# A change to a kernel

A Trainium2 kernel in raw Bass. Each change is traced through the code before it is run; then its result is given, and at the end why.

## The inputs

From the reference program:

~~~python
D_MODEL = 1024
BATCH = 1
SEQ = 128
DEPTH = 2
DEC_BATCH = 1
DEC_SEQ = 512
PAST_LEN = 128
GRID_W = 64
HEAD_DIM = 64
Q_BLOCK = 128
EPS = 1e-6
ROPE_THETA = 10000.0
MIX_WIDTH = D_MODEL
N_EVEN = (DEPTH + 1) // 2
N_ODD = DEPTH // 2
POOL_WINDOWS = (2, 4, 8, 16)
POOL_GROUPS = len(POOL_WINDOWS)
POOL_WIDTH = MIX_WIDTH // 4
POOL_GW = POOL_WIDTH // POOL_GROUPS
B_HEADS = (MIX_WIDTH - POOL_WIDTH) // HEAD_DIM
B_KV = B_HEADS // 3
EVEN_SIZES = (POOL_WIDTH, B_HEADS * HEAD_DIM, B_KV * HEAD_DIM, B_KV * HEAD_DIM)
C_HEADS = MIX_WIDTH // 2 // HEAD_DIM
C_KV = C_HEADS // 4
C_WINDOW = 128
D_HEADS = MIX_WIDTH // 2 // HEAD_DIM
NA_ROWS = 8
NA_COLS = 16
ODD_SIZES = (C_HEADS * HEAD_DIM, C_KV * HEAD_DIM, C_KV * HEAD_DIM,
             D_HEADS * HEAD_DIM, D_HEADS * HEAD_DIM, D_HEADS * HEAD_DIM)
D_FF = 2816
CONV_W = 3
kernel_name = 'hybrid_diffusion_prefix_trunk_step'
~~~

The reference program's inputs, by name, type and shape:

~~~text
x_prompt: float32 [1, 128, 1024]
x_sample: float32 [1, 512, 1024]
cache_b_k: float32 [1, 1, 128, 4, 64]
cache_b_v: float32 [1, 1, 128, 4, 64]
cache_c_k: float32 [1, 1, 128, 2, 64]
cache_c_v: float32 [1, 1, 128, 2, 64]
cache_d_k: float32 [1, 1, 128, 8, 64]
cache_d_v: float32 [1, 1, 128, 8, 64]
c: float32 [1, 1024]
c_ctx: float32 [1024]
w_mod: float32 [2, 1024, 6144]
b_mod: float32 [2, 6144]
g_mix_pre: float32 [2, 1024]
g_mix_post: float32 [2, 1024]
g_ffn_pre: float32 [2, 1024]
g_ffn_post: float32 [2, 1024]
w_in_even: float32 [1, 1024, 1536]
w_pool: float32 [1, 4, 64, 64]
pool_scale: float32 [1, 256]
g_q_b: float32 [1, 64]
g_k_b: float32 [1, 64]
w_in_odd: float32 [1, 1024, 2304]
sink_c: float32 [1, 8]
rpb_d: float32 [1, 8, 15, 31]
w_mix_out: float32 [2, 1024, 1024]
w_ffn_in: float32 [2, 1024, 5632]
w_ffn_conv: float32 [2, 3, 5632]
w_ffn_out: float32 [2, 2816, 1024]
~~~

## The kernel

This version passes the check below. Parts that the changes do not touch are left out, as marked.

~~~python
from contextlib import ExitStack
import concourse.bass as bass
from concourse import mybir
from concourse.alu_op_type import AluOpType as ALU
F32 = mybir.dt.float32
F32R = mybir.dt.float32r
ACT = mybir.ActivationFunctionType
AX = mybir.AxisListType
P = 128
D = 1024
KD = D // P
NS = 512
NP = 128
NT = NS + NP
HT = NT // 2
DH = 64
SCALE = DH ** -0.5
BIG = 3e38
EPS = 1e-6
# ... lines 20 to 28 left out
CTX0, PR0 = NS, NS + NP
# ... lines 30 to 43 left out
        self.kind, self.it, self.pair, self.t, self.half = kind, it, pair, t, half
# ... lines 45 to 51 left out
        self.lo = NS - P * len(self.tiles)
        self.q0 = P * t
        self.rows = slice(DH * half, DH * half + DH)
# ... lines 55 to 58 left out
        self.head = 2 * it + pair + 4 * half if kind == "C" else 4 * it + 2 * pair + half
# ... lines 60 to 64 left out
    for pairs in PAIRS:
        units = []
        for kind, it, i in pairs:
# ... lines 68 to 77 left out
def program(nc, a, o):
    with ExitStack() as ctx:
# ... lines 80 to 89 left out
        def sem(name):
            return ctx.enter_context(nc.semaphore(name))
# ... lines 92 to 104 left out
        cos = sb("cos", [P, NS])
        sin = sb("sin", [P, NS])
        maskc = sb("maskc", [P, 7 * P])
        pb4 = sb("pb4", [P, NT])
        wpool = sb("wpool", [P, 2, P])
        hsel = sb("hsel", [P, 8, 16])
        spare = sb("spare", [P, P])
        maskd = sb("maskd", [P, 64])
        ident = sb("ident", [P, P])
        onesd = sb("onesd", [P, P])
# ... lines 115 to 125 left out
        gqk = small[:, 2:4]
# ... lines 127 to 142 left out
        kh = over("kh", [P, 3, 6 * P], F32R)
# ... lines 144 to 151 left out
        qk = over("qk", [P, 13, 6 * P])
# ... lines 153 to 155 left out
        v0 = over("v0", [P, 6, 2 * P])
        cwide0 = over("cwide0", [P, 2, 1024])
        ring0 = [over(f"ring0_{b}", [P, 1024])[:, :] for b in range(2)]
# ... lines 159 to 161 left out
        yf = y[:, :, :].rearrange("p k n -> p (k n)")
        def ring(base, n, width, where=work):
            return [where[:, base + i * width:base + (i + 1) * width] for i in range(n)]
# ... lines 165 to 174 left out
        icnt = ring(4 * AW, 2, NT)
        erow = ring(0, 4, RPB)
        pts = work[:, 3968:5248].rearrange("p (s n) -> p s n", s=2)
# ... lines 178 to 189 stand in the diff
        bankB = [ps[:, 1, 0:HT], ps[:, 3, 0:HT]]
        latent = [ps[:, 0, :], ps[:, 2, :]]
        context = [ps[:, 1, 0:NP], ps[:, 3, 0:NP]]
        turned = [ps[:, 4, :], ps[:, 6, :]]
        turned_ctx = [ps[:, 5, 0:NP], ps[:, 7, 0:NP]]
# ... lines 195 to 202 stand in the diff
        s_unit = sem("unit_multiplied")
        s_fa = sem("first_half_read")
        s_fb = sem("second_half_read")
        s_const = sem("constants_loaded")
        s_ctx = sem("cached_context_loaded")
# ... lines 208 to 216 left out
        s_mused = sem("mod_chunk_summed")
# ... lines 218 to 233 left out
        s_tu = sem("normed_used")
        s_hh = sem("h_hi")
# ... lines 236 to 247 stand in the diff
        s_fro = sem("rope_done")
        s_small = sem("q_gain_and_sink_signed")
        s_zero = sem("zero_column_ready")
        s_kh = sem("k_hi")
        s_kl = sem("k_lo")
# ... lines 253 to 266 left out
        s_pf = sem("pool_out_scaled")
# ... lines 268 to 279 left out
        s_out = sem("new_kv_stored")
        s_outx = sem("x_stored")
        block = ctx.enter_context(nc.Block())
# ... lines 283 to 289 stand in the diff
        n_const = len(CONSTS)
        def chunk(t, k):
            return t[:, bass.ds(k, 1), :].rearrange("p a n -> p (a n)")
        def part(t, k, f, n):
            return t[:, bass.ds(k, 1), f:f + n].rearrange("p a n -> p (a n)")
# ... lines 295 to 305 left out
        def _(sp):
            w8, w11 = a["w8"], a["w11"]
# ... lines 308 to 314 left out
            sp.dma_start(x[:, :, :].rearrange("p k n -> p (k n)"), a["x"]).then_inc(s_x, 16)
            with sp.Fori(1, 4) as it:
                for s in range(4):
                    sp.wait_ge(s_mlo, 4 * it + s - 3)
                    sp.dma_start(mraw[s], a["wmod"][bass.ds(4 * it + s, 1)].rearrange("a p n -> (a p) n")
                                 ).then_inc(s_mraw[s], 16)
            sp.dma_start(cwide0[:, :, :].rearrange("p a n -> p (a n)"), a["cwide"]).then_inc(s_cwide, 16)
            def wide(n, s, src, idx, kk):
                sp.wait_ge(s_lo, n - 1)
                load(src[bass.ds(idx, 1)], s, kk * P)
            def chunk_in(m, b, ring):
                sp.dma_start(ring[b], a["wmodt"][bass.ds(m, 1)].rearrange("a p n -> (a p) n")).then_inc(s_mch[b], 16)
            for b in range(2):
# ... lines 328 to 338 stand in the diff
            sp.dma_start(cwide1[:, :, :].rearrange("p a n -> p (a n)"), a["cwide"]).then_inc(s_cwide, 16)
            sp.wait_ge(s_mused, 12)
            for b in range(2):
                chunk_in(12 + b, b, ring0)
            with sp.Fori(0, 3) as p:
                for s in range(2):
                    wide(2 * p + (16 + s), s, w8, 2 * p + (16 + s), 8)
                    sp.wait_ge(s_mused, 4 * p + (2 * s + 14))
# ... lines 347 to 350 left out
            sp.wait_ge(s_t, 24)
# ... lines 352 to 355 left out
            def half(pairs, n0, w0, m0, d0, ffl):
# ... lines 357 to 408 left out
        def _(act):
            def hi(s, kk, pair):
                act.wait_ge(s_raw[s], 16 * pair + 16)
                act.wait_ge(s_unit, 2 * pair + (s + 1))
                nc.scalar.activation(whi[:, s, 0:kk * P], raw[:, s, 0:kk * P], ACT.Copy).then_inc(s_hi, 1)
# ... lines 414 to 500 left out
            def unit_pair(pair, dsts, k2=KD, scale=1.0):
                for s in range(2):
                    act.wait_ge(s_unit, 2 * pair + (s + 3))
                    hi(s, k2, pair + 1)
                    copy_a(dsts[s], s, scale)
            def value_pair(pair, v, col):
                act.wait_ge(s_unit, 2 * pair + 4)
                for s in range(2):
                    hi(s, KD, pair + 1)
# ... lines 510 to 527 stand in the diff
                negm = stat8[:, 1, q:q + 1]
                act.wait_ge(s_neg, j + 1)
                if job.kind == "C":
                    act.nop(nofuse=True)
                    nc.scalar.activation(sinks[:, job.unit - 30, half:half + 1], sink[:, job.head:job.head + 1], ACT.Exp,
                                         bias=negm, scale=-1.0).then_inc(s_es, 1)
                probs = pb[j % 4][:, job.lo:NT]
                nc.scalar.activation(probs, probs, ACT.Exp, bias=negm, scale=-1.0,
                                     accum_out=sums[:, job.unit, half:half + 1]).then_inc(s_p, 1)
            def copy_turned(job):
                if not job.prompt:
# ... lines 539 to 541 left out
                    nc.scalar.activation(pts[:, job.half, job.lo:NS], turned_probs[job.half][:, job.lo:NS],
                                         ACT.Copy).then_inc(s_pta, 1)
            def attention(layer):
                for unit in UNITS_OF[layer]:
                    for job in unit:
# ... lines 547 to 561 stand in the diff
                for f, src in ((0, turned[c]), (NS, turned_ctx[c])):
                    n = NS if f == 0 else NP
                    nc.scalar.activation(y[:, c, f:f + n], src, ACT.Copy, scale=pscale[:, c:c + 1]).then_inc(s_pf, 1)
            attention(0)
            act.wait_ge(s_pf, 4)
            def mix_in_hi(layer):
                act.wait_ge(s_oe, (30, 70)[layer])
                for c in range(KD):
                    nc.scalar.activation(hh[:, c, :], y[:, c, :], ACT.Copy).then_inc(s_oth, 1)
                load_sqrt()
            mix_in_hi(0)
            def y_phase(phase, norm, copies, squares):
                u0, n = UNITS[phase]
                def f(h, s, u):
                    if copies:
                        copy_a(part(y, 2 * h + s, 0, HT), s)
                    if squares:
                        act.wait_ge(s_fa, u + 3)
                        act.wait_ge(s_fb, u + 3)
                        square(2 * h + s, norm, chunk(y, 2 * h + s), s)
                run(phase, f)
            def ffn_half(layer, half):
                phase = (layer, f"fin{half}")
                u0 = UNITS[phase][0]
                f0 = 22 * layer + FH * half
                def f(h, s, u):
                    fp = h + f0
                    act.wait_ge(s_cv, 2 * h + (2 * f0 + s + 1))
                    copy_a(ub[s][:, 1:1 + HT], s)
                    act.wait_ge(s_fa, u + 3)
                    act.wait_ge(s_fb, u + 3)
                    if s == 0:
                        act.wait_ge(s_sg, fp + 1)
                    act.wait_ge(s_ffm, fp + 1)
                    nc.scalar.activation(cb[s], ub[s][:, 1:1 + CW], ACT.Copy,
                                         scale=wconv[:, bass.ds(2 * h + (2 * f0 + s), 1), 1]).then_inc(s_c1, 1)
                    if s == 1:
                        act.wait_ge(s_cv, 2 * h + (2 * f0 + 3))
                        nc.scalar.activation(sg, cb[0], ACT.Silu).then_inc(s_sg, 1)
                        act.wait_ge(s_ffm, fp + 2)
                        nc.scalar.activation(ffh[:, bass.ds(h, 1), :].rearrange("p a n -> p (a n)"), fft,
                                             ACT.Copy).then_inc(s_ffh, 1)
                run(phase, f)
# ... lines 605 to 651 left out
        def _(dve):
            V = nc.vector
            def lo(s, kk, u):
                dve.wait_ge(s_hi, u + 1)
                V.tensor_tensor(wlo[:, s, 0:kk * P], raw[:, s, 0:kk * P], whi[:, s, 0:kk * P].bitcast(F32),
                                ALU.subtract).then_inc(s_lo, 1)
            def mod_chunk(m, b, n, ring, cwide, product):
                dve.wait_ge(s_mch[b], 16 * n)
                dve.wait_ge(s_mused, m)
                for st, out in ((0, product), (1, ring[b])):
                    last = V.scalar_tensor_tensor(out=out, in0=ring[b], scalar=1.0, in1=cwide[:, st, :], op0=ALU.mult,
                                                  op1=ALU.mult, accum_out=mod[:, st, bass.ds(m + 16, 1)])
                last.then_inc(s_mused, 1)
# ... lines 665 to 693 left out
            def copy_b(dsts, s, scale=None):
                f = 0
                for dst in dsts:
                    n = HT if len(dsts) == 1 else (NS - HT, NP)[f > 0]
                    if scale is None:
                        last = V.tensor_copy(dst, bankB[s][:, f:f + n])
                    else:
                        last = V.tensor_scalar(dst, bankB[s][:, f:f + n], scale, None, ALU.mult)
                    f += n
                last.then_inc(s_fb, 1)
            def unit_pair(pair, dsts, k2=KD, after=None, scale=None):
                for s in range(2):
                    dve.wait_ge(s_unit, 2 * pair + (s + 3))
                    copy_b(dsts[s], s, scale)
                    lo(s, k2, 2 * pair + (s + 2))
                    if after is not None:
                        after(pair, s)
            def reciprocal(n):
                dve.wait_ge(s_std, n + 1)
                V.reciprocal(std[:, 0:5], std[:, 0:5]).then_inc(s_rec, 1)
# ... lines 714 to 768 left out
            V.tensor_scalar(gqk[:, 0:1], gqk[:, 0:1], -SCALE, None, ALU.mult).then_inc(s_small, 1)
            V.tensor_scalar(sink, sink, -1.0, None, ALU.mult).then_inc(s_small, 1)
            V.memset(spare[:, 0:1], 0.0).then_inc(s_zero, 1)
            for st in range(2):
                V.tensor_tensor(mod[:, st, 0:16], ps[:, 4, 0:32].rearrange("p (c s) -> p s c", s=2)[:, st, :],
                                bmod[:, 0:16], ALU.add).then_inc(s_modb, 1)
            dve.wait_ge(s_modb, 2)
            for st in range(2):
                V.scalar_tensor_tensor(out=coef[:, 0, st, 0, :], in0=mod_col(0, 1, st), scalar=1.0, in1=gains[:, 0, 0, :],
                                       op0=ALU.add, op1=ALU.mult).then_inc(s_coef, 1)
            pre_norm(0, 0)
            def value_pair(pair, v, col):
                dve.wait_ge(s_unit, 2 * pair + 4)
                V.tensor_copy(v[:, 2:4, bass.ds(col, 2 * P)], ps[:, 1, :].rearrange("p (t n) -> p t n", t=2))
                V.tensor_copy(v[:, 5, bass.ds(col, 2 * P)], ps[:, 2, 0:2 * P]).then_inc(s_fb, 2)
# ... lines 784 to 793 stand in the diff
                    copy_b((apad[s][:, PAD + HT:PAD + NS], apad[s][:, AP0:AP0 + NP]), s)
# ... lines 795 to 846 stand in the diff
                                           in1=maskc[:, m0:m0 + NT - job.lo], scale=1.0,
                                           scalar=sink[:, job.head:job.head + 1], op0=ALU.add, op1=ALU.min,
                                           accum_out=negm).then_inc(s_neg, 1)
                    return
                elif not job.prompt:
                    e = 2 * job.pair + job.half
                    r0 = (7 - 2 * job.t) * 64
                    dve.wait_ge(s_e, 4 * job.it + e + 1)
                    V.tensor_tensor_reduce(out=sbuf[:, 0:NS], in0=scores_of(job, 0, NS), in1=erow[e][:, r0:r0 + NS],
                                           scale=1.0, scalar=BIG, op0=ALU.add, op1=ALU.min,
                                           accum_out=stat8[:, 0, q:q + 1]).then_inc(s_mx, 1)
# ... lines 858 to 864 stand in the diff
                dve.wait_ge(s_pt, b.index + 1)
                if a.unit:
                    dve.wait_ge(s_o, a.unit)
                V.tensor_copy(pts[:, :, NS:NT], ps[:, 5, 0:2 * NP].rearrange("p (h n) -> p h n", h=2)).then_inc(s_ptb, 1)
            def invert(unit):
# ... lines 870 to 872 left out
                if a.kind == "C":
                    V.tensor_tensor(own, own, sinks[:, a.unit - 30, :], ALU.add).then_inc(s_den, 1)
                    dve.wait_ge(s_den, a.unit - 30 + 1)
                V.reciprocal(own, own).then_inc(s_rinv, 1)
# ... lines 877 to 895 left out
            def prepare_attention(n, slots):
                for i, (slot_, chunk_) in enumerate(slots):
                    dve.wait_ge(s_kh, 2 * n + i + 1)
# ... lines 899 to 905 stand in the diff
                def low(c):
# ... lines 907 to 911 left out
            def y_phase(phase, add, mods=None):
                u0, n = UNITS[phase]
                if mods is not None:
                    mods(0, -1)
                if add:
                    dve.wait_ge(s_fa, u0 + 2)
                    dve.wait_ge(s_fb, u0 + 2)
                def f(h, s, u, split):
                    if add:
                        ya = part(y, 2 * h + s, 0, HT)
                        yb = part(y, 2 * h + s, HT, HT)
                        V.tensor_tensor(ya, bankA[s], ya, ALU.add).then_inc(s_fa, 1)
                        V.tensor_tensor(yb, bankB[s], yb, ALU.add).then_inc(s_fb, 1)
                    else:
                        copy_b([part(y, 2 * h + s, HT, HT)], s)
                    split()
                def after(h, s):
                    if not (isinstance(h, int) and 2 * h + s == n - 1):
                        mods(2 * h, s)
                run(phase, f, after if mods is not None else None)
            def ffn_half(layer, half, mods=None):
                f0 = 22 * layer + FH * half
                def after(h, s):
                    if s == 1:
                        mods(h)
                def f(h, s, u, split):
                    fp = h + f0
                    cu = 2 * h + (2 * f0 + s)
                    dve.wait_ge(s_cv, cu + 1)
                    copy_b([ub[s][:, 1 + HT:1 + NS], ub[s][:, UP0:UP0 + NP]], s)
                    split()
                    dve.wait_ge(s_c1, cu + 1)
                    V.scalar_tensor_tensor(out=cb[s], in0=ub[s][:, 0:CW], scalar=wconv[:, bass.ds(cu, 1), 0], in1=cb[s],
                                           op0=ALU.mult, op1=ALU.add).then_inc(s_c2, 1)
                    dve.wait_ge(s_c2, cu + 1)
                    V.scalar_tensor_tensor(out=cb[s], in0=ub[s][:, 2:UW], scalar=wconv[:, bass.ds(cu, 1), 2], in1=cb[s],
                                           op0=ALU.mult, op1=ALU.add).then_inc(s_cv, 1)
                    if s == 1:
                        dve.wait_ge(s_cv, cu + 3)
                        dve.wait_ge(s_sg, fp + 2)
                        dve.wait_ge(s_ffl, fp + 1)
                        V.tensor_tensor(fft[:, 0:NS], sg[:, 0:NS], cb[1][:, 0:NS], ALU.mult)
                        V.tensor_tensor(fft[:, NS:NT], sg[:, CP0:CW], cb[1][:, CP0:CW], ALU.mult).then_inc(s_ffm, 1)
                        dve.wait_ge(s_ffh, fp + 1)
                        V.tensor_tensor(chunk(ffl, h), fft, chunk(ffh, h).bitcast(F32), ALU.subtract).then_inc(s_ffl, 1)
# ... lines 957 to 963 stand in the diff
                def f(i, s):
                    for b in range(2):
                        mod_chunk(2 * i + (2 * s + m0 + 2 + b), b, i + (s + 1 + (n0, n1)[b]), ring1, cwide1, product1)
                return f
            def ffn(layer):
# ... lines 969 to 972 left out
                dve.wait_ge(s_uzero, 6 * (layer + 1))
# ... lines 974 to 983 stand in the diff
                    ffn_half(1, 0)
                    y_phase((1, "fout0"), False)
                    ffn_half(1, 1)
# ... lines 987 to 992 left out
            ffn(0)
# ... lines 994 to 1004 stand in the diff
                          scale=scale)
# ... lines 1006 to 1012 stand in the diff
                qk_pair(h, 8)
            dve.wait_ge(s_unit, 2 * p1 + 12 + 3)
            copy_b((qk[:, 12, HT:NS], qk[:, 12, PR0:PR0 + NP]), 0)
            lo(0, KD, 2 * p1 + 14)
# ... lines 1017 to 1025 stand in the diff
            prepare_attention(1, ((2, 12),))
            attention(1)
# ... lines 1028 to 1031 left out
            ffn(1)
            post_norm(1, 3)
# ... lines 1034 to 1044 stand in the diff
                G.tensor_tensor(kl[:, slot_, :], chunk(qk, chunk_), kh[:, slot_, :].bitcast(F32),
                                ALU.subtract).then_inc(s_stage, 1)
# ... lines 1047 to 1053 stand in the diff
                    pool.wait_ge(s_stage, before)
                    stage_k(i, 2 * it + 8 + i, before)
# ... lines 1056 to 1058 left out
                for f, src, w in pieces:
                    G.tensor_copy(qh[:, i, f:f + w], qk[:, qc, src:src + w]).then_inc(s_stage, 1)
                pool.wait_ge(s_stage, before + 2)
                pool.nop(nofuse=True)
                for f, src, w in pieces:
                    G.tensor_tensor(ql[:, i, f:f + w], qk[:, qc, src:src + w], qh[:, i, f:f + w].bitcast(F32),
                                    ALU.subtract).then_inc(s_stage, 1)
# ... lines 1066 to 1072 stand in the diff
            for c in range(2):
                pool.dma_start(icnt[c], a["icnt"][c]).then_inc(s_icnt, 16)
# ... lines 1075 to 1080 left out
            for c in range(2):
                pool.wait_ge(s_fa, c + 3)
                pool.wait_ge(s_fb, c + 3)
# ... lines 1084 to 1092 left out
                for f, src, n in ((0, PAD, NS), (NS, AP0, NP)):
                    for rows, t in ((slice(0, 64), t0), (slice(64, P), t1)):
                        step(G.tensor_tensor(icnt[c][rows, f:f + n], t[rows, src:src + n], icnt[c][rows, f:f + n],
                                             ALU.mult))
# ... lines 1097 to 1105 stand in the diff
                    stage("B", it, i, JOBS * (2 * it + i - 1) if it else 0)
            pool.wait_ge(s_stage, 24)
            pool.wait_ge(s_unit, UNITS[(1, "in")][0] + 2)
            pool.dma_start(qk[:, 8:13, CTX0:PR0], a["kctx1"]).then_inc(s_ctx1, 16)
            pool.dma_start(v1[:, 4, :], a["vctx1"]).then_inc(s_ctx1, 16)
            pool.wait_ge(s_hl, 24 + 2)
            def load_bias(e, head):
                pool.dma_start(erow[e], a["rpb"][head]).then_inc(s_eload[e], 16)
            def mask_bias(e, n):
                pool.wait_ge(s_eload[e], 16 * n)
                r = erow[e].rearrange("p (r c) -> p r c", c=64)
                G.tensor_tensor(r, maskd[:, :].unsqueeze(1).to_broadcast([P, 15, 64]), r,
                                ALU.subtract).then_inc(s_e, 1)
# ... lines 1119 to 1127 stand in the diff
                stage("C", 0, i, 0)
            for e in range(4):
# ... lines 1130 to 1143 left out
        def _(pe):
            T = nc.tensor
# ... lines 1146 to 1148 left out
            def unit(s, u, kk, hi, lo):
# ... lines 1150 to 1152 left out
                for k in range(kk):
                    for n, (w, h) in enumerate(((whi, hi), (whi, lo), (wlo, hi))):
                        st, sp_ = k == 0 and n == 0, k == kk - 1 and n == 2
                        T.matmul(bankA[s], slot(w, s, k), h[:, k, 0:HT], start=st, stop=sp_)
                        last = T.matmul(bankB[s], slot(w, s, k), h[:, k, HT:NT], start=st, stop=sp_)
                last.then_inc(s_unit, 1)
            def first_down(u, f0):
# ... lines 1160 to 1162 left out
                for k in range(FH):
                    pe.wait_ge(s_ffl, f0 + k + 2)
                    for n, (w, h) in enumerate(((whi, ffh), (whi, ffl), (wlo, ffh))):
                        st, sp_ = k == 0 and n == 0, k == FH - 1 and n == 2
                        T.matmul(bankA[0], slot(w, 0, k), h[:, k, 0:HT], start=st, stop=sp_)
                        last = T.matmul(bankB[0], slot(w, 0, k), h[:, k, HT:NT], start=st, stop=sp_)
                last.then_inc(s_unit, 1)
            def unit_v(s, u):
                pe.wait_ge(s_lo, u + 1)
                pe.wait_ge(s_fa, u + 1)
                pe.wait_ge(s_fb, u + 1)
                for t in range(5):
                    out = latent[s][:, t * P:(t + 1) * P] if t < 4 else context[s]
                    for k in range(KD):
                        for n, (w, h) in enumerate(((whi, hh), (whi, hl), (wlo, hh))):
# ... lines 1178 to 1184 stand in the diff
                for t in range(5):
                    out = ps[:, t // 2, t % 2 * 2 * P:(t % 2 + 1) * 2 * P].rearrange("p (a n) -> p a n", a=2)
                    for k in range(KD):
# ... lines 1188 to 1193 stand in the diff
            def stat(n, k, s):
                first, last = (k == 0, k == KD - 1) if isinstance(k, int) else (False, False)
# ... lines 1196 to 1211 left out
            def mod_turn(n, b):
                pe.wait_ge(s_mrow, n + 1)
                for j in range(4):
                    last = T.matmul(ps[:, 4, bass.ds(8 * n + 2 * j, 2)], mrow[b][:, j * P:(j + 1) * P],
                                    sel[:, :], start=True, stop=True)
                last.then_inc(s_mt, 1)
            def mod_blocks(h, first=False):
                for b in range(2):
                    for s in range(4):
                        pe.wait_ge(s_mlo, 8 * h + (4 * b + s + 1))
                        for kk in range(2):
# ... lines 1223 to 1225 left out
                            last = T.matmul(ps[0:4, 5 + b, :], cst[:, k, :], ml[:, s % 2, kk * 512:(kk + 1) * 512],
# ... lines 1227 to 1243 left out
            def pair_chunk(k):
                for s in range(2):
                    for n, (w, h) in enumerate(((whi, hh), (whi, hl), (wlo, hh))):
                        st, sp_ = k == 0 and n == 0, k == KD - 1 and n == 2
                        T.matmul(bankA[s], slot(w, s, k), h[:, k, 0:HT], start=st, stop=sp_)
                        last = T.matmul(bankB[s], slot(w, s, k), h[:, k, HT:NT], start=st, stop=sp_)
                    if k == KD - 1:
                        last.then_inc(s_unit, 1)
            def first_pair(u0, hl0):
                pe.wait_ge(s_lo, u0 + 2)
                pe.wait_ge(s_fa, u0 + 2)
                pe.wait_ge(s_fb, u0 + 2)
                for k in range(KD):
                    pe.wait_ge(s_hl, hl0 + k + 3)
# ... lines 1258 to 1276 stand in the diff
                    pe.wait_ge(s_stage, a.staged)
                if a.index:
# ... lines 1279 to 1289 left out
            def turn_probs(job):
                j, half = job.index, job.half
# ... lines 1292 to 1300 left out
            def sum_values(unit, v):
# ... lines 1302 to 1313 left out
                for job in unit:
                    inverse = sums[:, job.unit, job.half:job.half + 1].to_broadcast([P, DH])
                    last = T.matmul(values_bank[job.rows, P:2 * P], inverse, ident[:, :], start=True, stop=True)
                last.then_inc(s_o, 1)
            def attention(layer, v):
# ... lines 1319 to 1324 stand in the diff
                    if i + 2 < len(units):
# ... lines 1326 to 1336 stand in the diff
                pe.wait_ge(s_lo, u0 + 2)
                pe.wait_ge(s_fa, u0 + 2)
                pe.wait_ge(s_fb, u0 + 2)
# ... lines 1340 to 1404 left out
def kernel(x_prompt, x_sample, cache_b_k, cache_b_v, cache_c_k, cache_c_v, cache_d_k, cache_d_v,
# ... lines 1406 to 1420 left out
    def feature_major(t):
        return t.T.reshape(-1, P, t.shape[0]).transpose(1, 0, 2)
    def cols(vec):
        return vec.reshape(-1, P).T
# ... lines 1425 to 1431 stand in the diff
    qc = qc.reshape(D, 8, DH)[:, [0, 4, 1, 5, 2, 6, 3, 7]].reshape(D, 512)
    odd = np.concatenate([qc, qd, kd, kc, vc, vd], axis=1)
# ... lines 1434 to 1437 left out
    w8, w11, conv = [], [], []
    for layer, w_in in ((0, even), (1, odd)):
# ... lines 1440 to 1454 left out
    before, after, zero = np.where(j >= i, 0.0, -low), np.where(j <= i, 0.0, -low), np.zeros((P, P))
# ... lines 1456 to 1460 left out
    for g, win in enumerate((2, 4, 8, 16)):
        for f, n in ((0, NS), (NS, NP)):
            tt = np.arange(n)
            cnt = np.clip(tt - win // 2 + win, 0, n) - np.clip(tt - win // 2, 0, n)
# ... lines 1465 to 1471 stand in the diff
    row = 1 + np.arange(15)[None, :, None] - (qp // 64)[:, None, None]
    off = np.arange(64)[None, None, :] - (qp % 64)[:, None, None] + 15 + 48
# ... lines 1474 to 1485 left out
    arrays = {
# ... lines 1487 to 1493 left out
        "cvec": np.stack([cols(c[0]), cols(c_ctx)], axis=2).reshape(P, 2 * KD),
        "gains": gains_in, "small": small_in, "wpool": wp, "wconv": np.concatenate(conv, axis=1),
# ... lines 1496 to 1502 stand in the diff
    nc = bacc.Bacc("TRN2", target_bir_lowering=False, num_devices=1)
    ins = {n: nc.dram_tensor(f"in_{n}", t.shape, F32, kind="ExternalInput").ap() for n, t in arrays.items()}
# ... lines 1505 to 1510 left out
    k0, v0 = token_major(r["out_k0"]), r["out_v0"]
# ... lines 1512 to 1516 left out
~~~

## The check

Each version is built for the chip and then run in the instruction-level simulator with its race detector on. The run must end, and the outputs must be finite and agree with the reference within bounds. A version can fail by a data race, a semaphore race, a deadlock, NaN or inf, wrong values, a read of memory that it has not written, or a refusal by the build. The simulator fills memory that was never written with NaN and refuses most reads of bytes that still belong to an earlier tile. The race detector takes semaphore waits and drains, with what follows from them, as order. Queue order serves between TensorE's matmuls and transposes, except in the row-tile case below; on another engine it does not order a compute instruction's write after an earlier compute instruction's read, whatever the distance. It also counts as data races, when nothing orders them, two engines on one PSUM bank and 32-partition quadrant, reads included; two matmuls from different row tiles of one tiling mode into one bank and quadrant; and two Pool instructions in which different Q7 cores both read or both write the same 16 partitions, the cores being counted from each operand's start partition. A wait on an engine's compute instruction covers its earlier compute instructions. Most reads of SBUF or PSUM bytes last written under another tensor's name are refused, padding included.

## Change 1, to the kernel above

~~~diff
--- before.py
+++ after.py
@@ -178,12 +178,9 @@
         product0 = work[:, 4096:5120]
         ring1 = [work[:, 2572:2572 + 1024], work[:, 3968:3968 + 1024]]
         mrow = [yf[0:4, i * 512:(i + 1) * 512] for i in range(2)]
-        fsh, ft1, ft2 = (ring(1024 * i, 2, NS, yf) for i in range(3))
-        fqn = ring(3072, 2, NS, yf)
         qkf = qk[:, :, :].rearrange("p k n -> p (k n)")
-        fback = qkf[0:16, 6144:6144 + 8 * P]
-        fstd = qkf[0:16, 7168:7168 + NT]
-        frec = qkf[0:16, 7808:7808 + NT]
+        rope_temps = [(ring(6144, 2, NS, qkf), ring(7168, 2, NS, qkf)), (ring(0, 2, NS, yf), ring(1024, 2, NS, yf))]
+        hst = spare[:, 16:96].rearrange("p (t n) -> p t n", n=16)
         ps = ctx.enter_context(nc.psum_tensor("ps", [P, 8, 512], F32))
         psf = ps[:, :, :].rearrange("p b n -> p (b n)")
         bankA = [ps[:, 0, 0:HT], ps[:, 2, 0:HT]]
@@ -195,8 +192,7 @@
         statA, statB = ps[:, 5, 0:HT], ps[:, 6, 0:HT]
         token_sums = psf[:, 3072:3072 + NT].rearrange("p (t n) -> p t n", n=P)
         inverse_rows = psf[:, 2048:2048 + NT]
-        hrecA = [ps[:, 5, 0:HT], ps[:, 3, 0:HT]]
-        hrecB = [ps[:, 6, 0:HT], ps[:, 4, 0:HT]]
+        key_inverse = [psf[:, 3072:3072 + NT], psf[:, 2048:2048 + NT]]
         s_raw = [sem("weights_loaded_0"), sem("weights_loaded_1")]
         s_hi = sem("weights_hi")
         s_lo = sem("weights_lo")
@@ -236,12 +232,11 @@
         s_hl = sem("h_lo")
         s_pool = sem("pool_step")
         s_icnt = sem("pool_counts_loaded")
-        s_fsq = sem("head_square")
         s_fst = sem("head_squares_summed")
         s_fstd = sem("head_deviation")
         s_frec = sem("head_reciprocal")
         s_frb = sem("head_reciprocal_spread")
-        s_fn = sem("head_normed")
+        s_kn = sem("key_normed")
         s_fsh = sem("rope_swapped")
         s_ft1 = sem("rope_sin_part")
         s_ft2 = sem("rope_cos_part")
@@ -283,7 +278,7 @@
         def slot(t, s, k):
             return t[:, s, k * P:(k + 1) * P]
         CONSTS = [("cos", cos[:, :]), ("sin", sin[:, :]), ("maskd", maskd[:, :]),
-                  ("ident", ident[:, :]), ("onesd", onesd[:, :]), ("hsel", hsel[:, :, :]), ("fback", fback),
+                  ("ident", ident[:, :]), ("onesd", onesd[:, :]), ("hsel", hsel[:, :, :]),
                   ("wpool", wpool[:, :, :]), ("sel", sel[:, :]),
                   ("wconv", wconv[:, :, :]), ("bmod", bmod[:, :]), ("gains", gains[:, :, :, :]),
                   ("small", small[:, :])]
@@ -328,11 +323,19 @@
                 chunk_in(b, b, ring0)
             for s in range(2):
                 wide(2 + s, s, w8, 2 + s, 8)
-            with sp.Fori(0, 5) as p:
+            with sp.Fori(0, 4) as p:
                 for s in range(2):
                     wide(2 * p + (4 + s), s, w8, 2 * p + (4 + s), 8)
-                    sp.wait_ge(s_mused, 2 * p + (s + 1))
-                    chunk_in(2 * p + (2 + s), s, ring0)
+                sp.wait_ge(s_mused, p + 2)
+                chunk_in(p + 2, 1, ring0)
+            chunk_in(6, 0, ring0)
+            for s in range(2):
+                wide(12 + s, s, w8, 12 + s, 8)
+            sp.wait_ge(s_mused, 6)
+            chunk_in(7, 1, ring0)
+            for m in range(8, 12):
+                sp.wait_ge(s_mused, m - 1)
+                chunk_in(m, m % 2, ring0)
             for s in range(2):
                 wide(14 + s, s, w8, 14 + s, 8)
             sp.wait_ge(s_oe, 30)
@@ -510,18 +513,20 @@
                 nc.scalar.activation(v[:, 0:2, bass.ds(col, 2 * P)], ps[:, 0, :], ACT.Copy).then_inc(s_fa, 2)
             act.wait_ge(s_azero, 1)
             unit_pair(0, [apad[s][:, PAD:PAD + HT] for s in range(2)])
-            with act.Fori(0, 4) as h:
-                unit_pair(h + 1, [part(qk, 2 * h + s, 0, HT) for s in range(2)])
-                for s in range(2):
-                    act.wait_ge(s_fa, 2 * h + s + 5)
-                    act.wait_ge(s_fb, 2 * h + s + 5)
-                    act.nop(nofuse=True)
-                    for f, src, n in ((0, 0, NS), (NS, PR0, NP)):
-                        nc.scalar.activation(part(y, 2 * h + s, f, n), part(qk, 2 * h + s, src, n),
-                                             ACT.Square).then_inc(s_fsq, 1)
+            def head_pair(pair, gain):
+                for s in range(2):
+                    c = 2 * pair + (s - 2)
+                    act.wait_ge(s_unit, 2 * pair + (s + 3))
+                    hi(s, KD, pair + 1)
+                    nc.scalar.activation(part(qk, c, 0, HT), bankA[s], ACT.Copy, scale=gain)
+                    nc.scalar.activation(part(y, c, 0, HT), bankA[s], ACT.Square)
+                    nc.scalar.activation(part(y, c, HT, HT), bankB[s], ACT.Square).then_inc(s_fa, 1)
+            act.wait_ge(s_small, 1)
+            head_pair(1, gqk[:, 1:2])
+            with act.Fori(2, 5) as pair:
+                head_pair(pair, gqk[:, 0:1])
             act.wait_ge(s_fst, 1)
-            nc.scalar.activation(fstd[:, 0:HT], statA[0:16], ACT.Sqrt, bias=EPS).then_inc(s_fstd, 1)
-            nc.scalar.activation(fstd[:, HT:NT], statB[0:16], ACT.Sqrt, bias=EPS).then_inc(s_fstd, 1)
+            nc.scalar.activation(hst, token_sums[:, :, 0:16], ACT.Sqrt, bias=EPS).then_inc(s_fstd, 1)
             value_pair(5, v0, 0)
             def exponent(job):
                 j, q, half = job.index, job.col, job.half
@@ -547,15 +552,14 @@
                         exponent(job)
                     for job in unit:
                         copy_turned(job)
-            act.wait_ge(s_fro, 8 + 2)
-            act.wait_ge(s_fn, 16)
+            act.wait_ge(s_kn, 4)
             act.wait_ge(s_unit, 12 + 2)
             act.wait_ge(s_ctx, 32)
             for i in range(2):
-                nc.scalar.activation(kh[:, i, :], qk[:, 6 + i, :], ACT.Copy).then_inc(s_kh, 1)
+                nc.scalar.activation(kh[:, i, :], qk[:, i, :], ACT.Copy).then_inc(s_kh, 1)
             act.wait_ge(s_fa, 12 + 2)
             act.wait_ge(s_fb, 12 + 2)
-            act.dma_start(o["k0"], qk[:, 6:8, PR0:PR0 + NP]).then_inc(s_out, 16)
+            act.dma_start(o["k0"], qk[:, 0:2, PR0:PR0 + NP]).then_inc(s_out, 16)
             act.dma_start(o["v0"], v0[:, 5, :]).then_inc(s_out, 16)
             for c in range(2):
                 act.wait_ge(s_otp, c + 1)
@@ -784,10 +788,8 @@
                 for s in range(2):
                     lo(s, KD, 2 * pair + (s + 2))
             dve.wait_ge(s_azero, 1)
-            def early(pair, s):
-                mod_chunk(2 * pair + s, s, pair + 1, ring0, cwide0, product0)
-            def unit_early(pair, dsts):
-                unit_pair(pair, dsts, after=early)
+            def early(s):
+                mod_chunk(s, s, 1, ring0, cwide0, product0)
             def first_early():
                 for s in range(2):
                     dve.wait_ge(s_unit, s + 3)
@@ -795,52 +797,57 @@
                     lo(s, KD, s + 2)
                     if s == 0:
                         dve.wait_ge(s_cwsilu, 1)
-                    early(0, s)
+                    early(s)
             first_early()
-            with dve.Fori(0, 4) as h:
-                unit_early(h + 1, [(part(qk, 2 * h + s, HT, NS - HT), part(qk, 2 * h + s, PR0, NP)) for s in range(2)])
-            dve.wait_ge(s_small, 2)
-            dve.wait_ge(s_fstd, 2)
-            V.reciprocal(frec, fstd).then_inc(s_frec, 1)
-            value_pair(5, v0, 0)
-            def head_norm(c, g, s):
-                dve.wait_ge(s_frb, c + 1)
-                dve.wait_ge(s_fro, c + 1)
-                for f, n, rec_ in ((0, HT, hrecA[s]), (HT, NS - HT, hrecB[s][:, 0:NS - HT])):
-                    last = V.scalar_tensor_tensor(out=fqn[s][:, f:f + n], in0=part(qk, c, f, n), scalar=g, in1=rec_,
-                                                  op0=ALU.mult, op1=ALU.mult)
-                last.then_inc(s_fn, 1)
-                pr = part(qk, c, PR0, NP)
-                V.scalar_tensor_tensor(out=pr, in0=pr, scalar=g, in1=hrecB[s][:, NS - HT:HT], op0=ALU.mult,
-                                       op1=ALU.mult).then_inc(s_fn, 1)
-            def rope_products(r, s):
+            def rope(c, r, s, temps):
+                swapped, straight = temps[0][s], temps[1][s]
+                rows = part(qk, c, 0, NS)
                 dve.wait_ge(s_fro, r + 1)
-                dve.wait_ge(s_fn, 2 * r + 2)
-                dve.nop(nofuse=True)
-                V.stream_shuffle(fsh[s], fqn[s], [i ^ 1 for i in range(32)]).then_inc(s_fsh, 1)
-                V.tensor_tensor(ft2[s], fqn[s], cos[:, :], ALU.mult).then_inc(s_ft2, 1)
-            def rope_sum(c, r, s):
+                V.stream_shuffle(swapped, rows, [i ^ 1 for i in range(32)]).then_inc(s_fsh, 1)
+                V.tensor_tensor(straight, rows, cos[:, :], ALU.mult).then_inc(s_ft2, 1)
+                dve.wait_ge(s_fsh, r + 1)
+                V.tensor_tensor(swapped, swapped, sin[:, :], ALU.mult).then_inc(s_ft1, 1)
                 dve.wait_ge(s_ft1, r + 1)
                 dve.wait_ge(s_ft2, r + 1)
-                V.tensor_tensor(part(qk, c, 0, NS), ft1[s], ft2[s], ALU.add).then_inc(s_fro, 1)
-            def rope_pair(h, r0, norm):
-                for s in range(2):
-                    norm(2 * h + s, 2 * h + (r0 + s), s)
-                    rope_products(2 * h + (r0 + s), s)
-                for s in range(2):
-                    rope_sum(2 * h + s, 2 * h + (r0 + s), s)
-            with dve.Fori(0, 3) as h:
-                rope_pair(h, 0, lambda c, r, s: head_norm(c, gqk[:, 0:1], s))
-            rope_pair(3, 0, lambda c, r, s: head_norm(c, gqk[:, 1:2], s))
+                V.tensor_tensor(rows, swapped, straight, ALU.add).then_inc(s_fro, 1)
+            def head_pair(pair, gain):
+                for s in range(2):
+                    c = 2 * pair + (s - 2)
+                    dve.wait_ge(s_unit, 2 * pair + (s + 3))
+                    copy_b((part(qk, c, HT, NS - HT), part(qk, c, PR0, NP)), s, gain)
+                    lo(s, KD, 2 * pair + (s + 2))
+                    dve.wait_ge(s_fa, 2 * pair + (s + 3))
+                    dve.wait_ge(s_fb, 2 * pair + (s + 3))
+                    rope(c, c, s, rope_temps[0])
+                mod_chunk(pair + 1, 1, pair + 1, ring0, cwide0, product0)
+            dve.wait_ge(s_small, 2)
+            head_pair(1, gqk[:, 1:2])
+            with dve.Fori(2, 5) as pair:
+                head_pair(pair, gqk[:, 0:1])
+            mod_chunk(6, 0, 2, ring0, cwide0, product0)
+            mod_chunk(7, 1, 6, ring0, cwide0, product0)
+            dve.wait_ge(s_fstd, 1)
+            V.reciprocal(hst, hst).then_inc(s_frec, 1)
+            mod_chunk(8, 0, 3, ring0, cwide0, product0)
+            dve.wait_ge(s_fro, 8 + 2)
+            for i in range(2):
+                dve.wait_ge(s_frb, i + 1)
+                for f, src, w in ((0, 0, NS), (NS, PR0, NP)):
+                    rows = qk[:, i, src:src + w]
+                    V.tensor_tensor(rows, rows, key_inverse[i][:, f:f + w], ALU.mult).then_inc(s_kn, 1)
+            mod_chunk(9, 1, 7, ring0, cwide0, product0)
+            value_pair(5, v0, 0)
             def neg_max(job):
                 j, q, sbuf = job.index, job.col, pb[job.index % 4]
                 negm = stat8[:, 1, q:q + 1]
                 dve.wait_ge(s_sc, j + 1)
                 if j >= 4:
                     dve.wait_ge(s_pt, j - 3)
-                least, c0, zero = BIG, job.lo, maskc[:, P:P + 1]
+                least, c0, zero, scale = BIG, job.lo, maskc[:, P:P + 1], 1.0
                 if job.kind == "B":
                     zero = spare[:, 0:1]
+                    head = 2 * (2 + job.it + 3 * job.pair) + job.half
+                    scale = hst[:, job.t, head:head + 1]
                 elif job.kind == "C":
                     m0 = job.mask_from
                     V.tensor_tensor_reduce(out=sbuf[:, job.lo:NT], in0=scores_of(job, job.lo, NT),
@@ -858,7 +865,7 @@
                     dve.wait_ge(s_mx, job.latent - 80 + 1)
                     least, c0 = stat8[:, 0, q:q + 1], NS
                 V.tensor_tensor_reduce(out=sbuf[:, c0:NT], in0=scores_of(job, c0, NT),
-                                       in1=zero.to_broadcast([P, NT - c0]), scale=1.0, scalar=least, op0=ALU.add,
+                                       in1=zero.to_broadcast([P, NT - c0]), scale=scale, scalar=least, op0=ALU.add,
                                        op1=ALU.min, accum_out=negm).then_inc(s_neg, 1)
             def copy_turned(unit):
                 a, b = unit
@@ -899,7 +906,7 @@
                     V.tensor_tensor(kl[:, slot_, :], qk[:, chunk_, :], kh[:, slot_, :].bitcast(F32),
                                     ALU.subtract).then_inc(s_kl, 1)
             dve.wait_ge(s_unit, 12 + 2)
-            prepare_attention(0, ((0, 6), (1, 7)))
+            prepare_attention(0, ((0, 0), (1, 1)))
             dve.wait_ge(s_zero, 1)
             attention(0)
             def mix_in_lo(layer):
@@ -957,7 +964,7 @@
                 run((layer, f"fin{half}"), f, after if mods is not None else None)
             def mods_mix(i, s):
                 for b in range(2):
-                    mod_chunk(2 * i + (2 * s + 12 + b), b, i + (s + 7), ring0, cwide0, product0)
+                    mod_chunk(2 * i + (2 * s + 12 + b), b, i + (s + (5, 9)[b]), ring0, cwide0, product0)
             def mods_fin(m0, n0):
                 return lambda h: mod_chunk(h + m0, 1, h + n0, ring1, cwide1, product1)
             def mods_fout(m0, n0, n1):
@@ -974,10 +981,10 @@
                 dve.wait_ge(s_out, 32 * (layer + 1))
                 if layer == 0:
                     dve.wait_ge(s_cwsilu, 2)
-                    ffn_half(0, 0, mods_fin(26, 14))
-                    y_phase((0, "fout0"), False, mods_fout(37, 14, 25))
-                    ffn_half(0, 1, mods_fin(53, 33))
-                    y_phase((0, "fout1"), True, mods_fout(64, 22, 44))
+                    ffn_half(0, 0, mods_fin(26, 16))
+                    y_phase((0, "fout0"), False, mods_fout(37, 12, 27))
+                    ffn_half(0, 1, mods_fin(53, 35))
+                    y_phase((0, "fout1"), True, mods_fout(64, 20, 46))
                     finish_mod(80, 40, 96, 6, ((0, 3), (1, 0), (1, 1), (1, 2), (1, 3)))
                     dve.wait_ge(s_coef, 16)
                 else:
@@ -994,11 +1001,10 @@
             post_norm(0, 3)
             pre_norm(1, 0)
             p1 = UNITS[(1, "in")][0] // 2
-            def take_plain(c, r, s):
+            def rope_plain(c, r, s):
                 dve.wait_ge(s_fa, c + (2 * p1 + 3))
                 dve.wait_ge(s_fb, c + (2 * p1 + 3))
-                dve.wait_ge(s_fro, r + 1)
-                V.tensor_copy(fqn[s], part(qk, c, 0, NS)).then_inc(s_fn, 2)
+                rope(c, r, s, rope_temps[1])
             def qk_pair(h, first, scale=None):
                 unit_pair(h + (p1 + first // 2), [(part(qk, 2 * h + (first + s), HT, NS - HT),
                                                    part(qk, 2 * h + (first + s), PR0, NP)) for s in range(2)],
@@ -1006,7 +1012,8 @@
             dve.wait_ge(s_again, 48)
             with dve.Fori(0, 2) as h:
                 qk_pair(h, 0, -SCALE)
-                rope_pair(h, 8, take_plain)
+                for s in range(2):
+                    rope_plain(2 * h + s, 2 * h + (8 + s), s)
             with dve.Fori(0, 2) as h:
                 qk_pair(h, 4, -SCALE)
             with dve.Fori(0, 2) as h:
@@ -1017,9 +1024,7 @@
             dve.wait_ge(s_unit, 2 * p1 + 13 + 3)
             V.tensor_copy(v1[:, 5, 0:P], context[1]).then_inc(s_fb, 1)
             lo(1, KD, 2 * p1 + 15)
-            take_plain(12, 12, 0)
-            rope_products(12, 0)
-            rope_sum(12, 12, 0)
+            rope_plain(12, 12, 0)
             with dve.Fori(0, 2) as h:
                 value_pair(h + (p1 + 7), v1, 256 * h + P)
             dve.wait_ge(s_unit, UNITS[(1, "mix")][0] + 2)
@@ -1034,11 +1039,6 @@
         @block.gpsimd
         def _(pool):
             G = nc.gpsimd
-            def rope_sin(pairs, r0):
-                with pool.Fori(0, pairs) as h:
-                    for s in range(2):
-                        pool.wait_ge(s_fsh, 2 * h + (r0 + s + 1))
-                        G.tensor_tensor(ft1[s], fsh[s], sin[:, :], ALU.mult).then_inc(s_ft1, 1)
             def stage_k(slot_, chunk_, before):
                 G.tensor_copy(kh[:, slot_, :], chunk(qk, chunk_)).then_inc(s_stage, 1)
                 pool.wait_ge(s_stage, before + 1)
@@ -1047,7 +1047,7 @@
             staged = [0]
             def stage(kind, it, i, free):
                 before = staged[0]
-                qc = {"B": it + 3 * i, "C": 2 * it + i, "D": 2 * it + 4 + i}[kind]
+                qc = {"B": 2 + it + 3 * i, "C": 2 * it + i, "D": 2 * it + 4 + i}[kind]
                 if free:
                     pool.wait_ge(s_sc, free)
                 if kind == "D":
@@ -1066,7 +1066,7 @@
                 staged[0] = before + 4
             for name, dst in CONSTS:
                 pool.dma_start(dst, a[name]).then_inc(s_const, 16)
-            pool.dma_start(qk[:, 6:8, CTX0:PR0], a["kctx0"]).then_inc(s_ctx, 16)
+            pool.dma_start(qk[:, 0:2, CTX0:PR0], a["kctx0"]).then_inc(s_ctx, 16)
             pool.dma_start(v0[:, 4, :], a["vctx0"]).then_inc(s_ctx, 16)
             pool.wait_ge(s_hl, 8 + 2)
             G.memset(work[:, 0:2 * AW], 0.0).then_inc(s_azero, 1)
@@ -1097,9 +1097,7 @@
                     step(G.tensor_tensor(icnt[c][:, f:f + n], icnt[c][:, f:f + n], apad[c][:, src:src + n],
                                          ALU.subtract))
             assert steps[0] == POOL_STEPS
-            rope_sin(4, 0)
             pool.wait_ge(s_fro, 8 + 2)
-            pool.wait_ge(s_fn, 16)
             pool.wait_ge(s_unit, 12 + 2)
             for it in range(3):
                 for i in range(2):
@@ -1119,9 +1117,6 @@
             for e in range(4):
                 load_bias(e, e)
             pool.wait_ge(s_again, 48)
-            rope_sin(2, 8)
-            pool.wait_ge(s_fsh, 13)
-            G.tensor_tensor(ft1[0], fsh[0], sin[:, :], ALU.mult).then_inc(s_ft1, 1)
             pool.wait_ge(s_fro, 13 + 2)
             pool.wait_ge(s_unit, UNITS[(1, "mix")][0] + 2)
             for i in range(2):
@@ -1178,7 +1173,7 @@
                             last = T.matmul(out, h[:, k, t * P:(t + 1) * P], slot(w, s, k),
                                             start=k == 0 and n == 0, stop=k == KD - 1 and n == 2)
                 last.then_inc(s_unit, 1)
-            def pair_v(u):
+            def pair_v(u, between=None):
                 pe.wait_ge(s_lo, u + 2)
                 pe.wait_ge(s_fa, u + 2)
                 pe.wait_ge(s_fb, u + 2)
@@ -1188,6 +1183,8 @@
                         for n, (w, h) in enumerate(((whi, hh), (whi, hl), (wlo, hh))):
                             last = T.matmul(out, h[:, k, t * P:(t + 1) * P], w[:, :, k * P:(k + 1) * P],
                                             start=k == 0 and n == 0, stop=k == KD - 1 and n == 2)
+                    if t == 2 and between is not None:
+                        between()
                 last.then_inc(s_unit, 2)
             def dense(s, u):
                 unit(s, u, KD, hh, hl)
@@ -1258,19 +1255,23 @@
                     pair_chunk(k)
             first_pair(0, 0)
             dense_pairs(2, 4)
-            pe.wait_ge(s_fsq, 2 * 8)
             for c in range(8):
-                T.matmul(statA[0:16], hsel[:, c, :], y[:, c, 0:HT], start=c == 0, stop=c == 7)
-                last = T.matmul(statB[0:16], hsel[:, c, :], y[:, c, HT:NT], start=c == 0, stop=c == 7)
+                pe.wait_ge(s_fa, c + 2 + 3)
+                for t in range(5):
+                    last = T.matmul(token_sums[:, t, :], y[:, c, t * P:(t + 1) * P],
+                                    hsel[:, c, :].unsqueeze(1).to_broadcast([P, 8, 16]),
+                                    start=c == 0 and t in (0, 4), stop=c == 7 and t in (3, 4))
             last.then_inc(s_fst, 1)
-            pair_v(10)
-            pe.wait_ge(s_frec, 1)
-            for c in range(8):
-                if c >= 2:
-                    pe.wait_ge(s_fn, 2 * (c - 1))
-                s = c % 2
-                T.matmul(hrecA[s], fback[:, c * P:(c + 1) * P], frec[:, 0:HT], start=True, stop=True)
-                T.matmul(hrecB[s], fback[:, c * P:(c + 1) * P], frec[:, HT:NT], start=True, stop=True).then_inc(s_frb, 1)
+            def spread_keys():
+                pe.wait_ge(s_frec, 1)
+                for i in range(2):
+                    for t in range(5):
+                        for half in range(2):
+                            c = 2 * i + half
+                            last = T.matmul(key_inverse[i][DH * half:DH * half + DH, t * P:(t + 1) * P],
+                                            hst[:, t, c:c + 1].to_broadcast([P, DH]), ident[:, :], start=True, stop=True)
+                    last.then_inc(s_frb, 1)
+            pair_v(10, spread_keys)
             def scores(unit):
                 a, b = unit
                 if a.t == 0:
@@ -1319,6 +1320,8 @@
                 units = UNITS_OF[layer]
                 for unit in units[0:2]:
                     scores(unit)
+                if layer == 0:
+                    pe.wait_ge(s_pf, 4)
                 for i, (a, b) in enumerate(units):
                     turn_probs(a)
                     turn_probs(b)
@@ -1326,11 +1329,11 @@
                         scores(units[i + 2])
                     sum_values((a, b), v)
             pe.wait_ge(s_pool, POOL_STEPS)
-            pe.wait_ge(s_kl, 2)
+            pe.wait_ge(s_kn, 4)
             for c in range(2):
                 T.matmul(turned[c], wpool[:, c, :], icnt[c][:, 0:NS], start=True, stop=True)
                 T.matmul(turned_ctx[c], wpool[:, c, :], icnt[c][:, NS:NT], start=True, stop=True).then_inc(s_otp, 1)
-            pe.wait_ge(s_pf, 4)
+            pe.wait_ge(s_kl, 2)
             attention(0, v0)
             def mix_pair(layer):
                 u0 = UNITS[(layer, "mix")][0]
@@ -1425,7 +1428,7 @@
     order = [0, 3, 1, 4, 2, 5, 6, 9, 7, 10, 8, 11]
     e = w_in_even[0]
     q = e[:, 256:1024].reshape(D, 12, DH)[:, order].reshape(D, 768)
-    even = np.concatenate([e[:, 0:256], q, e[:, 1024:]], axis=1)
+    even = np.concatenate([e[:, 0:256], e[:, 1024:1280], q, e[:, 1280:]], axis=1)
     w = w_in_odd[0]
     qc, kc, vc, qd, kd, vd = (w[:, i:j] for i, j in ((0, 512), (512, 640), (640, 768), (768, 1280), (1280, 1792),
                                                      (1792, 2304)))
@@ -1465,7 +1468,6 @@
             counts[g // 2, 64 * (g % 2):64 * (g % 2) + 64, f:f + n] = 1.0 / cnt
     pair, half = np.arange(8)[None, :, None], np.arange(P)[:, None, None] // 64
     hsel_t = (2 * pair + half == np.arange(16)[None, None, :])
-    fback_t = hsel_t.transpose(2, 1, 0).reshape(16, 8 * P)
     padded = np.zeros((8, 17, 31 + 96), np.float32)
     padded[:, 1:16, 48:79] = rpb_d[0]
     qp = np.arange(P)
@@ -1496,7 +1498,7 @@
         "kctx0": feature_major(cache_b_k[0, 0].reshape(NP, 256)), "vctx0": cache_b_v[0, 0].reshape(NP, 256),
         "kctx1": feature_major(odd_k), "vctx1": odd_v, "rpb": rpb_rows,
         "cos": cos_t, "sin": sin_t, "maskc": maskc_t, "maskd": maskd_t, "icnt": counts, "ident": np.eye(P),
-        "onesd": np.full((P, P), 1.0 / D), "hsel": hsel_t / 64.0, "fback": fback_t,
+        "onesd": np.full((P, P), 1.0 / D), "hsel": hsel_t / 64.0,
     }
     arrays = {n: np.ascontiguousarray(t, dtype=np.float32) for n, t in arrays.items()}
     shapes = {"x": (P, KD * NT), "k0": (P, 2, NP), "v0": (P, 256), "k1": (P, 5, NP), "v1": (P, NT)}
~~~

### Trace

1. Hunks, in order.
   - Temps: `fsh/ft1/ft2/fqn` in `yf` and `fback/fstd/frec` go. `rope_temps` (`qkf` 6144..8191, and `yf` 0..2047) and `hst = spare[:, 16:96]` arrive.
   - PSUM: `hrecA/hrecB` go. `key_inverse` is `psf` 3072..3711 (banks 6, 7) and 2048..2687 (banks 4, 5).
   - Semaphores: `s_fsq` and `s_fn` go, `s_kn` arrives. The `fback` constant goes.
   - SP: mod chunks 2 to 5 and 7 use ring slot 1, chunk 6 uses slot 0, and 8 to 11 alternate.
   - ACT: `head_pair` copies and squares straight from PSUM; one Sqrt into `hst`; keys move to chunks 0 and 1.
   - DVE: `rope`, `head_pair`, key normalisation, `scale` in `neg_max`, new mod counts, `rope_plain`.
   - Pool: `rope_sin` goes, and query chunks shift by 2.
   - PE: per-token head sums, `spread_keys` inside `pair_v`, an `s_kn` wait arrives, and the `s_kl` and `s_pf` waits move.
   - Host: even weight columns are reordered, `fback_t` goes.

2. Do the chunk loads and DVE counts agree? Slot 1 receives 1,2,3,4,5,7,9,11 and slot 0 receives 0,6,8,10.
   - First trip: `head_pair(1)` runs `mod_chunk(2, 1, 2)`, the second load on slot 1.
   - Middle: pair 3 runs chunk 4 with n=4. Last: pair 4 runs chunk 5 with n=5.
   - Then (6,0,2), (7,1,6), (8,0,3), (9,1,7) all match.
   - `mods(0, -1)` gives chunks 10 and 11 with n = -1+5 = 4 and -1+9 = 8, also matching. Chunks 12 and 13 take 5 and 9; chunks 24 and 25 take 11 and 15.
   - `mods_fin(26, 16)` ends at 26, `mods_fout(37, 12, 27)` ends at 19 and 34, then 35..45, then 20 and 46. All agree.

3. Can SP and DVE block each other? At p=0 SP needs `s_lo` 3 and 4, from `first_early`, then `s_mused` 2, which also comes from there. At p=3 it needs `s_lo` 9 and 10 (from `head_pair(3)`) and `s_mused` 5 (chunk 4, same call). `wide(12+s)` needs 11 and 12, supplied by `head_pair(4)` before chunk 5. For m=11 it needs `s_mused` 10, reached by `mod_chunk(9, ...)` before `value_pair(5)`. No cycle. Each reload waits for the previous use of its slot.

4. ACT `head_pair` against DVE `head_pair`, for pair 1, s 0, c 0. ACT: `act.wait_ge(s_unit, 2 * pair + (s + 3))`, that is 5; `hi(s, KD, pair + 1)`; then Copy and Square from `bankA[0]`; then `nc.scalar.activation(part(y, c, HT, HT), bankB[s], ACT.Square).then_inc(s_fa, 1)`. DVE: `dve.wait_ge(s_unit, 5)`, then `copy_b(..., s, gain)`, which issues two `V.tensor_scalar(dst, bankB[s][:, f:f + n], ...)` reads and increments `s_fb`. Both engines read `bankB[0] = ps[:, 1, 0:HT]`, bank 1, on all four quadrants. What orders them?

5. Orders tested.
   - ACT first: DVE would need `s_fa` 5 or this unit's `s_hi` before `copy_b`. Its `s_hi` wait is inside `lo`, after `copy_b`. Its `dve.wait_ge(s_fa, 2 * pair + (s + 3))` comes later still, before `rope`. Even `s_hi` would only cover ACT's `hi`, which precedes the Square.
   - DVE first: ACT would need `s_fb` 5. ACT's `head_pair` has no `s_fb` wait.
   - Through raw weights: `hi` waits for load n=4, issued after `s_lo` 3, i.e. `lo` of unit 2 in `first_early`. That precedes the `copy_b` in question, so it says nothing about it.
   - `s_small` is raised before all of this.
   
   Nothing orders the two reads. The Trainium skill's PSUM page says that ScalarE and VectorE on one bank and quadrant collide even when both read, and the check counts that as a data race.

6. Middle and last trips. Pair 3, s 1: both wait for `s_unit` 10 and both read bank 3. Pair 4, s 1: both wait for 12, bank 3 again. The conflict repeats on all eight units. The old code copied `bankA` on ACT and `bankB` on DVE, and squared from `qk` after `s_fa` and `s_fb`; that separation is gone. `value_pair` still separates the engines: bank 0 for ACT, banks 1 and 2 for DVE.

7. Head sums: `start=c == 0 and t in (0, 4)` clears bank 6 and then bank 7, and t 1 to 3 overwrite on clear bits. PE waits for `s_fa` c+5, matching unit c+2. The moving operand is `[P, 8, 16]` and the output `[P, 128]`: 128 elements each. `pair_v` reshapes its output to match its operand; whether the builder requires that does not show in the printed lines.

8. `spread_keys`: `s_frec` follows ACT's read of banks 6 and 7 through `s_fstd`. Column `2 * i + half` matches `hsel`. `pair_v` uses banks 0 to 2, disjoint from banks 4 to 7. DVE reads `key_inverse[0]` after `s_frb` 1, while PE writes banks 4 and 5. The pool matmuls wait for `s_kn` 4, so they come after those reads.

9. Query scale: chunk `2 + it + 3 * i` gives head `2 * (2 + it + 3 * pair) + half`, as coded. A positive per-token factor commutes with RoPE and with the minimum. `hst` is ordered before DVE's reads by `s_frb`. Whether `scale` may be a pointer is not settled by the printed text.

10. The `s_pf` wait moved after the first scores. The score banks stand in left-out lines, so this stays undecided and is not needed for the verdict.

11. Weighing: values, counts and progress hold in the printed lines. The unordered ACT Square and DVE `copy_b` on bank 1, at the first head unit, are certain in the code and early in the run. Builder refusals (step 7's shape, step 9's scale) are only possible. The forecast is a data race reported as a PSUM bank conflict.

Verdict before the run: it fails with a data race (chance of passing: 5 in 100).

### Result

The version failed with a data race.

~~~text
PsumBankConflict: PSUM bank conflict (core 0): Activation READ(ps) and the earlier DVE READ(ps) both use PSUM bank 1, partitions 0-31, and nothing orders them: the earlier instruction is DVE instruction #59 and engine Activation is only synchronized with DVE instructions through #50.
Prior Instruction I-3277 : DVE TensorScalarPtr out=[dt.float32@qk_90_set+640:[[9984, 128], [1, 128]]] in=[dt.float32@ps_set+704:[[4096, 128], [1, 128]], dt.float32@small_78_set+3:[[12, 128], [1, 1]]] op0=AluOpType.mult reverse0=False op1=AluOpType.bypass reverse1=False apply_transpose=False is_tensor_scalar_addr=False is_scalar_tensor_tensor=False is_tensor_tensor_scan=False negate_second_output=False  update:S[second_half_read]++1
Current Instruction I-868 : ACT Activation out=[dt.float32@y_50_set+320:[[5120, 128], [1, 320]]] in=[dt.float32@ps_set+512:[[4096, 128], [1, 320]], 0, 1, 0] func=ActivationFunctionType.Square  update:S[first_half_read]++1
~~~

## Trying a fix

Steps 4 to 6 of the trace found this. ACT I-868 is the Square of `bankB[0]`, bank 1; DVE I-3277, instruction #59, is `copy_b`'s 128-column read; Activation knows DVE only through #50. A `s_fb` wait before that Square orders all eight units, since both `head_pair` calls share it.

~~~diff
--- before.py
+++ after.py
@@ -521,4 +521,5 @@
                     nc.scalar.activation(part(qk, c, 0, HT), bankA[s], ACT.Copy, scale=gain)
                     nc.scalar.activation(part(y, c, 0, HT), bankA[s], ACT.Square)
+                    act.wait_ge(s_fb, 2 * pair + (s + 3))
                     nc.scalar.activation(part(y, c, HT, HT), bankB[s], ACT.Square).then_inc(s_fa, 1)
             act.wait_ge(s_small, 1)
~~~

The count is the one DVE itself awaits after `copy_b`, 5 for the first head unit and 12 for the last. `copy_b` needs nothing from ACT's Square, and `hi` runs before the new wait, so no cycle arises. `s_fa` still follows ACT's last bank read. The remaining risk is a hidden second fault: the pointer `scale` in `neg_max`, the broadcast `hsel` operand, or the score banks against the moved `s_pf` wait. Chance of passing: 77 in 100.

The patched version passed the check.

The patched version passed, so the single `s_fb` wait closes the bank conflict and no second fault was hiding behind it; it was not run on a chip. The patch cures the fault with one edge per unit. It gives up the overlap of ACT's second Square with DVE's `copy_b`; the direct reads from PSUM stay. Waiting on DVE's side for `s_fa` before `copy_b` would be another place.

## Why change 1 failed

The rule that decides the case is that two engines on one PSUM bank and quadrant need an order between them, even when both only read. It comes from the Trainium skill's PSUM page, and the check applies it too.

Before the change, ACT read only `bankA` and DVE only `bankB` in these units. The squares came from `qk` in SBUF, after waits for both `s_fa` and `s_fb`.

On a chip. The harm comes when the two reads overlap. The PSUM page measured ScalarE-read with VectorE-read raising `PSUM_COLLISION` and returning mostly wrong data. This kernel was not run on one.

The trace in hindsight. The forecast before the first run was right. Steps 4 and 5 decided it, and they hold: the shared `s_unit` wait orders neither reader, and `s_fb`, `s_fa`, `s_hi` and the raw loads each fail to order the pair.

Step 7's output shape and step 9's pointer `scale` were left open. The patched version keeps both lines and passed, so the check accepts them. Step 10 rested on left-out score banks; the moved `s_pf` wait also stands in the patched version and is clean there. The message does not report the later units named in step 6, but the same lines leave them without order.

To carry over. When a change makes one engine read a PSUM bank directly instead of an SBUF copy, list every other engine's reads and writes of that bank in the same quadrants and find what orders each against the new read. A shared wait on the matmul orders neither reader against the other.
